# A change to a kernel

A Trainium2 kernel in Tile. Each change is traced through the code before it is run; then its result is given, and at the end why.

## The inputs

From the reference program:

~~~python
D_MODEL = 1024
BATCH = 1
SEQ = 256
DEPTH = 1
DEC_BATCH = 8
DEC_SEQ = 4
PAST_LEN = 256
PAGE_SIZE = 128
HEAD_DIM = 64
N_HEADS_SB = 8
N_HEADS_MOBA = 8
SB_WIDTH = N_HEADS_SB * HEAD_DIM
MOBA_WIDTH = N_HEADS_MOBA * HEAD_DIM
IN_WIDTH = 3 * SB_WIDTH + 3 * MOBA_WIDTH + 2 * D_MODEL
ROPE_DIM = HEAD_DIM // 4
ROPE_THETA = 500000.0
SB_Q_BLOCK = 128
MOBA_BLOCK = 256
MOBA_TOPK = 3
MOBA_Q_CHUNK = 16
N_GROUPS = 4
EXPERTS_PER_GROUP = 4
N_EXPERTS = N_GROUPS * EXPERTS_PER_GROUP
TOP_K_IN_GROUP = 2
D_EXPERT = 256
NORM_EPS = 1e-6
POOL_NUM = 5
POOL_DEN = 4
kernel_name = "stickbreak_moba_hiermoe_decode_step"
_drawn_inputs = setup_inputs
def setup_inputs(seed: int = 0) -> dict:
    key = jax.random.key(seed)
    ks = jax.random.split(key, 24)
    n_pages = PAST_LEN // PAGE_SIZE
    n_phys = (DEC_BATCH * n_pages * POOL_NUM) // POOL_DEN
    f32 = jnp.float32
    nrm = lambda k, shape, scale: jax.random.normal(k, shape, f32) * scale
    pool_shape = (DEPTH, n_phys, PAGE_SIZE, N_HEADS_SB, HEAD_DIM)
    pool_shape_m = (DEPTH, n_phys, PAGE_SIZE, N_HEADS_MOBA, HEAD_DIM)
    perm = jax.random.permutation(ks[6], n_phys)
    page_table = perm[:DEC_BATCH * n_pages].reshape(DEC_BATCH, n_pages).astype(jnp.int32)
    return {
        "x_prompt": nrm(ks[0], (BATCH, SEQ, D_MODEL), 1.0),
        "x_sample": nrm(ks[1], (DEC_BATCH, DEC_SEQ, D_MODEL), 1.0),
        "cache_sb_k": nrm(ks[2], pool_shape, 1.0),
        "cache_sb_v": nrm(ks[3], pool_shape, 1.0),
        "cache_moba_k": nrm(ks[4], pool_shape_m, 1.0),
        "cache_moba_v": nrm(ks[5], pool_shape_m, 1.0),
        "page_table": page_table,
        "g_mix": 1.0 + nrm(ks[7], (DEPTH, D_MODEL), 0.01),
        "w_in": nrm(ks[8], (DEPTH, D_MODEL, IN_WIDTH), D_MODEL ** -0.5),
        "w_proj_sb": nrm(ks[9], (DEPTH, SB_WIDTH, D_MODEL), SB_WIDTH ** -0.5),
        "w_proj_moba": nrm(ks[10], (DEPTH, MOBA_WIDTH, D_MODEL), MOBA_WIDTH ** -0.5),
        "w_out": nrm(ks[11], (DEPTH, D_MODEL, D_MODEL), D_MODEL ** -0.5),
        "g_ffn": 1.0 + nrm(ks[12], (DEPTH, D_MODEL), 0.01),
        "w_router_group": nrm(ks[13], (DEPTH, D_MODEL, N_GROUPS), D_MODEL ** -0.5),
        "b_router_group": nrm(ks[14], (DEPTH, N_GROUPS), 0.01),
        "w_router_expert": nrm(ks[15], (DEPTH, D_MODEL, N_EXPERTS), D_MODEL ** -0.5),
        "b_router_expert": nrm(ks[16], (DEPTH, N_EXPERTS), 0.01),
        "w_expert_gate": nrm(ks[17], (DEPTH, N_EXPERTS, D_MODEL, D_EXPERT), D_MODEL ** -0.5),
        "w_expert_up": nrm(ks[18], (DEPTH, N_EXPERTS, D_MODEL, D_EXPERT), D_MODEL ** -0.5),
        "w_expert_down": nrm(ks[19], (DEPTH, N_EXPERTS, D_EXPERT, D_MODEL), D_EXPERT ** -0.5),
        "g_final": 1.0 + nrm(ks[20], (D_MODEL,), 0.01),
    }
def setup_inputs(seed=0):
    import zlib
    import numpy as np
    out = dict(_drawn_inputs(seed))
    spreads = {}
    factors = {'b_router_expert': 6.313, 'g_final': 5.893}
    for name, (base, spread) in spreads.items():
        noise = np.random.default_rng([zlib.crc32(name.encode()), seed]).standard_normal(out[name].shape)
        drawn = base * np.exp(spread * noise) if base else spread * noise
        out[name] = __import__('jax').numpy.asarray(drawn.astype(out[name].dtype))
    for name, factor in factors.items():
        out[name] = (out[name] * factor).astype(out[name].dtype)
    return out
~~~

## The kernel

This version passes the check below. Parts that the changes do not touch are left out, as marked.

~~~python
from collections import deque
import numpy as np
import concourse.bass as bass
import concourse.tile as tile
from concourse import mybir
F32 = mybir.dt.float32
F32R = mybir.dt.float32r
BF16 = mybir.dt.bfloat16
I32 = mybir.dt.int32
AF = mybir.ActivationFunctionType
ALU = mybir.AluOpType
AX = mybir.AxisListType
PSUM = bass.MemoryType.PSUM
DRAM = bass.MemoryType.DRAM
D = 1024
NP_, NS = 256, 32
NT = NP_ + NS
NB, NQ = 8, 4
NH, HD = 8, 64
PAGE = 128
NPHYS = 20
NE, FE = 16, 256
CAP = 64
EPS = 1e-6
NEG = -1e30
TW = (128, 128, 32)
def const_blob():
    p = np.arange(128)
    cols = {}
    cols["ident"] = np.eye(128)
    cols["strict"] = np.where(p[None, :] < p[:, None], 0.0, NEG)
    cols["incl"] = np.where(p[None, :] <= p[:, None], 0.0, NEG)
    b, q = p // 32, p % 4
    c = np.arange(32)
    for g in range(2):
        same = (c[None, :] // 4) == (b[:, None] + 4 * g)
        cols[f"ns{g}"] = np.where(same & (c[None, :] % 4 < q[:, None]), 0.0, NEG)
        cols[f"ni{g}"] = np.where(same & (c[None, :] % 4 <= q[:, None]), 0.0, NEG)
    half = 8
    inv = np.float32(500000.0) ** (-np.arange(half, dtype=np.float32) / np.float32(half))
    for t in range(3):
        pos = (t * 128 + p if t < 2 else NP_ + p % 4).astype(np.float32)
        ang = (pos[:, None] * inv[None, :].astype(np.float32)).astype(np.float32)
        co, si = np.cos(ang), np.sin(ang)
        cols[f"rope{t}"] = np.concatenate([co, co, -si, si], axis=1)
# ... lines 46 to 58 stand in the diff
        at[k] = (off, off + v.shape[1])
        off += v.shape[1]
        parts.append(v)
# ... lines 62 to 68 stand in the diff
        self.dense = deque()
        self.streams = []
    def spawn(self, gen, delay=0.0):
        self.streams.append([self.now + delay, gen])
    def add(self, gen):
        self.dense.append(gen)
    def step_dense(self):
        while self.dense:
            try:
                self.now += next(self.dense[0])
                return True
            except StopIteration:
                self.dense.popleft()
        return False
    def run(self, drain_dense=True):
        while True:
            for st in self.streams:
                if st[0] <= self.now:
                    try:
                        cost, lat = next(st[1])
                        self.now += cost
                        st[0] = self.now + lat
                    except StopIteration:
                        self.streams.remove(st)
                    break
            else:
                if not self.streams and not drain_dense:
                    return
                if self.step_dense():
                    continue
                if not self.streams:
                    return
                self.now = min(st[0] for st in self.streams)
def build(tc, I, O):
    nc = tc.nc
    V = nc.vector
    mm = nc.tensor.matmul
    cst = tc.alloc_tile_pool(name="cst", bufs=1)
    wp = tc.alloc_tile_pool(name="wp", bufs=3)
    gx = tc.alloc_tile_pool(name="gx", bufs=1)
    at = tc.alloc_tile_pool(name="at", bufs=1)
    ps = tc.alloc_tile_pool(name="ps", bufs=4, space=PSUM)
    dr = tc.alloc_tile_pool(name="dr", bufs=1, space=DRAM)
    order = tc.manual_schedule(engines={mybir.EngineType.PE})
# ... lines 113 to 141 stand in the diff
    newmask = [[bfc[:, 384 + 64 * g + 32 * x:384 + 64 * g + 32 * x + 32] for g in range(2)] for x in range(2)]
    rst1 = cst.tile([128, 128 + NT], F32, name="rst1")
    nc.gpsimd.memset(rst1, 1.0)
    nc.gpsimd.memset(rst1[:, 127:128], 0.0)
    rst, ones = rst1[:, 0:384], rst1[:, 128:128 + NT]
# ... lines 147 to 153 stand in the diff
    def rstd_of(ss, out, n):
        nc.scalar.activation(out, ss, AF.Ln, bias=epst[:n], scale=1.0 / D)
        nc.scalar.activation(out, out, AF.Exp, scale=-0.5)
    xT = gx.tile([128, 8, NT], F32, name="xT")
    xTh = gx.tile([128, 8, NT], F32R, tag="th", name="xTh")
# ... lines 159 to 169 stand in the diff
                nc.tensor.transpose(pv[:, k, :], xsrc[t][:, (4 * kk + k) * 128:(4 * kk + k + 1) * 128], ident[:n, :n])
            ks = slice(4 * kk, 4 * kk + 4)
            nc.scalar.copy(xT[:, ks, cols], pv)
            xg = at.tile([128, 4, 128], F32, tag="KT", name=f"xg{t}_{kk}", bufs=4)
# ... lines 174 to 188 stand in the diff
        V.tensor_scalar_mul(rb8, rb, 0.125)
    raws = {}
    def raw(key, parts):
        if key not in raws:
            t = wp.tile([128, 8, 256], F32, tag="raw", name=f"raw{key}")
            for (k0, k1, src) in parts:
                nc.sync.dma_start(t[:, k0:k1, :], src)
            raws[key] = t
        return raws[key]
    def split(src, name):
        h = wp.tile([128, 8, 128], F32R, tag="wh", name=f"h{name}")
        nc.scalar.copy(h, src)
        l = wp.tile([128, 8, 128], F32R, tag="wl", name=f"l{name}")
        V.tensor_sub(l, src, h.bitcast(F32))
        return h, l
    def held(name, h, l, k0, nk, mh, ml, o):
        for k in range(k0, k0 + nk):
            mm(o, h[:, k, :], mh[:, k, :], start=(k == k0), stop=False)
            mm(o, h[:, k, :], ml[:, k, :], start=False, stop=False)
            mm(o, l[:, k, :], mh[:, k, :], start=False, stop=(k == k0 + nk - 1))
            yield 370.0
    w_in = I["w_in"].rearrange("(k p) c -> p k c", p=128)
    def g1(ct, fin):
        c = ct // 2
        r = raw(f"i{c}", [(0, 8, w_in[:, :, c * 256:(c + 1) * 256])])
        h, l = split(r[:, :, (ct % 2) * 128:(ct % 2) * 128 + 128], f"i{ct}")
        pt = P("mm", f"g{ct}")
        yield from held(f"i{ct}", h, l, 0, 8, xTh, xTl, pt[:, 0:NT])
# ... lines 217 to 220 left out
    for i in range(3):
        t = at.tile([128, 384], F32, name=f"pad{i}")
        nc.gpsimd.memset(t[:, NT:384], 0.0)
        pad.append(t)
# ... lines 225 to 232 left out
    def store(dp, ds, j, nt):
        js = slice(j * 128, (j + 1) * 128)
        nc.sync.dma_start(O[dp].rearrange("(t p) c -> p t c", p=128)[:, :, js], nt[:, 0:2, :])
        nc.sync.dma_start(O[ds][:, js], nt[0:32, 2, :])
    def done(x):
        S[x]["left"] -= 1
        if S[x]["left"] == 0:
            drv.spawn(prompt_attn(x))
            start_sample(x)
    def start_sample(x):
# ... lines 243 to 251 left out
        drv.spawn(sample_attn(x), 2000)
    def to_nat(src, name):
        pt = P("at", f"nt{name}")
        pv = pt[:, 0:384].rearrange("p (t c) -> p t c", t=3)
        for t in range(3):
            nc.tensor.transpose(pv[:, t, :], src[:, t * 128:(t + 1) * 128], ident)
        return pv
    def k_plain(x, j):
        kT = S[x]["kT"]
        pt = P("at", f"ntk{x}{j}")
        pv = pt[:, 0:384].rearrange("p (t c) -> p t c", t=3)
        for t in range(3):
            nc.tensor.transpose(pv[:TW[t], t, :], kT[:, j, t * 128:t * 128 + TW[t]], ident)
        nt = at.tile([128, 3, 128], F32, tag="nat", name=f"nk{x}{j}", bufs=4)
        nc.any.tensor_copy(nt[:, 0:2, :], pv[:, 0:2, :])
        nc.any.tensor_copy(nt[0:32, 2, :], pv[0:32, 2, :])
        store(names[x][0], names[x][2], j, nt)
        done(x)
        yield 270.0, 0.0
    def v_plain(x, j, src):
        pv = to_nat(src, f"v{x}{j}")
        vn = S[x]["vn"][:, :, j * 128:(j + 1) * 128]
        nc.any.tensor_copy(vn, pv)
        store(names[x][1], names[x][3], j, vn)
        done(x)
        yield 330.0, 0.0
    rope_t = cc("rope0")[:, 0:1]
    r0 = AT["rope0"][0]
    rope_t = blob[:, r0:r0 + 96].rearrange("p (t c) -> p t c", t=3)
    def roped(x, j, src, isq):
        pv = to_nat(src, f"r{isq}{j}")
        nt = at.tile([128, 3, 128], F32, tag="nat", name=f"nr{isq}{j}", bufs=4)
        nc.any.tensor_copy(nt, pv)
# ... lines 285 to 287 left out
        G = nc.gpsimd
        G.tensor_mul(a, v[:, :, :, 0:16], rope_t[:, :, None, 0:16].broadcast_to([128, 3, 2, 16]))
        G.tensor_mul(b[:, :, :, 0:8], v[:, :, :, 8:16], rope_t[:, :, None, 16:24].broadcast_to([128, 3, 2, 8]))
        G.tensor_mul(b[:, :, :, 8:16], v[:, :, :, 0:8], rope_t[:, :, None, 24:32].broadcast_to([128, 3, 2, 8]))
# ... lines 292 to 294 left out
        yield 330.0, 2500.0
        pt = P("at", f"rt{isq}{j}")
        for t in range(3):
            n = TW[t]
            nc.tensor.transpose(pt[:, t * 128:t * 128 + n], nt[:n, t, :], ident[:n, :n])
        if isq:
            V.tensor_scalar_mul(S[x]["qT"][:, j, :], pt[:, 0:NT], 0.125)
        else:
            nc.any.tensor_copy(S[x]["kT"][:, j, :], pt[:, 0:NT])
        done(x)
        yield 270.0, 0.0
# ... lines 306 to 337 left out
        t = at.tile([128, 384], F32, tag="t1", name=f"t1{name}", bufs=2)
# ... lines 339 to 343 left out
        V.tensor_tensor_scan(out=t[:, :w][:, ::-1], data0=resets[:, ::-1], data1=s[:, :w][:, ::-1],
                             initial=0.0, op0=ALU.mult, op1=ALU.add)
# ... lines 346 to 359 left out
    def prompt_attn(x):
# ... lines 361 to 377 left out
        for i in range(9):
# ... lines 379 to 386 left out
            wait = max(0.0, t0[h] + lat - drv.now)
            if wait:
                yield 0.0, wait
# ... lines 390 to 395 left out
            if h % 2 == 0:
                po[j] = P("po", f"po{x}{j}")
            mm(po[j][lo:lo + 64, 0:256], vn[:, 0, h * 64:(h + 1) * 64], aT[:, 0:256], start=True, stop=False)
            mm(po[j][lo:lo + 64, 128:256], vn[:, 1, h * 64:(h + 1) * 64], aT[:, 256:384], start=False, stop=True)
            if h % 2 == 1:
                nc.any.tensor_copy(oT[:, 4 * x + j, 0:256], po[j][:, 0:256])
            yield 640.0, 0.0
    def pages(src, b, name):
        t = at.tile([128, 1024], F32, tag="pg", name=name, bufs=5)
        nc.gpsimd.indirect_dma_start(out=t, out_offset=None, in_=src,
                                     in_offset=bass.IndirectOffsetOnAxis(ap=pidx[:, b:b + 1], axis=0),
                                     bounds_check=NPHYS * PAGE // 2 - 1, oob_is_err=False)
        return t.rearrange("p (c d) -> p c d", c=2)
    def sample_attn(x):
        ck, cv = (I["cache_sb_k"], I["cache_sb_v"]) if x == 0 else (I["cache_moba_k"], I["cache_moba_v"])
        kT, vn, Qb = S[x]["kT"], S[x]["vn"], S[x]["Qb"]
        for G in range(2):
            pt = P("ss", f"ss{x}{G}")
            for j in range(4):
                mm(pt[:, 256:NT], Qb[:, j, 4 * G:4 * G + 4, :, :].rearrange("p b h q -> p (b h q)"), kT[:, j, 256:NT],
                   start=(j == 0), stop=False)
            mm(pt[:, 256:NT], identb, newmask[x][G], start=False, stop=True)
            yield 500.0, 0.0
            KT = []
            for bb in range(4):
# ... lines 421 to 423 left out
                for c in range(2):
                    pk = P("at", f"pk{x}{b}{c}")
                    pv = pk.rearrange("p (j t) -> p j t", j=4)
                    for j in range(4):
                        nc.tensor.transpose(pv[:, j, :], kp[:, c, j * 128:(j + 1) * 128], ident)
                    nc.any.tensor_copy(kt[:, :, c::2], pv)
                    yield 440.0, 700.0
                KT.append(kt)
            for j in range(4):
                for bb in range(4):
                    mm(pt[32 * bb:32 * bb + 32, 0:256], Qb[:, j, 4 * G + bb, :, :].rearrange("p h q -> p (h q)"),
                       KT[bb][:, j, :], start=(j == 0), stop=(j == 3))
            yield 1900.0, 0.0
            if x == 0:
                a = soft_sb(pt[:, 0:NT], NT, ones, f"s{x}{G}")
                yield 0.0, 4500.0
            else:
                a = soft_mx(pt, [(0, NT)], f"s{x}{G}")
                yield 0.0, 3000.0
            pa = P("at", f"pas{x}{G}")
            for c in range(2):
                nc.tensor.transpose(pa[:, c * 128:(c + 1) * 128], a[:, c:256:2], ident)
            nc.tensor.transpose(pa[0:32, 256:384], a[:, 256:NT], ident)
            aT = at.tile([128, 384], F32, tag="t3", name=f"aTs{x}{G}", bufs=2)
            nc.any.tensor_copy(aT[:, 0:256], pa[:, 0:256])
            nc.any.tensor_copy(aT[0:32, 256:384], pa[0:32, 256:384])
            yield 330.0, 1200.0
            po = P("at", f"pos{x}{G}")
            mm(po, aT[0:32, 256:384], vn[0:32, 2, :], start=True, stop=False)
            vps = [pages(cv, 4 * G + bb, f"vp{x}{G}{bb}") for bb in range(4)]
            for c in range(2):
                for bb in range(4):
                    mm(po[32 * bb:32 * bb + 32, :], aT[:, c * 128 + 32 * bb:c * 128 + 32 * bb + 32], vps[bb][:, c, :],
                       start=False, stop=(c == 1))
            om = at.tile([128, 512], F32, tag="om", name=f"om{x}{G}")
            V.tensor_mul(om.rearrange("p (h d) -> p h d", d=HD), po.rearrange("p (h d) -> p h d", d=HD),
                         cc("mask8")[:, :, None].broadcast_to([128, 8, HD]))
            yield 2700.0, 1200.0
            pd = P("at", f"pd{x}{G}")
            for j in range(4):
                mm(pd[:, j * 16:(j + 1) * 16], om[:, j * 128:(j + 1) * 128], cc("sel"), start=True, stop=True)
            nc.any.tensor_copy(oT[:, 4 * x:4 * x + 4, 256 + 16 * G:272 + 16 * G],
                               pd[:, 0:64].rearrange("p (j t) -> p j t", j=4))
            yield 430.0, 0.0
# ... lines 468 to 470 left out
    drv.add(g1(4, fin_k0(0)))
    drv.step_dense()
    bcast_rstd()
    for j in range(1, 4):
        drv.add(g1(4 + j, fin_k0(j)))
    for j in range(4):
        drv.add(g1(8 + j, fin_v(0, j)))
    for j in range(4):
        drv.add(g1(j, fin_q0(j)))
    for j in range(4):
        drv.add(g1(16 + j, fin_r(1, j, 0)))
    for j in range(4):
        drv.add(g1(12 + j, fin_r(1, j, 1)))
    for j in range(4):
        drv.add(g1(20 + j, fin_v(1, j)))
    for i in range(16):
        drv.add(g1(24 + i, fin_g(i)))
    drv.run()
    at.release()
    xm = tc.alloc_tile_pool(name="xm", bufs=1, side="right")
    x2 = xm.tile([128, 3, D], F32, name="x2")
    g2b = xm.tile([128, D], F32, name="g2b")
    nc.sync.dma_start(g2b, I["g_ffn"][None, :].broadcast_to([128, D]))
# ... lines 494 to 497 left out
    for x in range(2):
        sl = slice(4 * x, 4 * x + 4)
        nc.scalar.copy(oTh[:, sl, :], oT[:, sl, :])
        V.tensor_sub(oTl[:, sl, :], oT[:, sl, :], oTh[:, sl, :].bitcast(F32))
    wps = I["w_proj_sb"].rearrange("(j p) c -> p j c", p=128)
    wpm = I["w_proj_moba"].rearrange("(j p) c -> p j c", p=128)
    mh, ml = {}, {}
    def proj(ct):
        c = ct // 2
        cs = slice(c * 256, (c + 1) * 256)
        r = raw(f"p{c}", [(0, 4, wps[:, :, cs]), (4, 8, wpm[:, :, cs])])
        h, l = split(r[:, :, (ct % 2) * 128:(ct % 2) * 128 + 128], f"p{ct}")
        for x in range(2):
            pt = P("mm", f"p{ct}{x}")
            yield from held(f"p{ct}{x}", h, l, 4 * x, 4, oTh, oTl, pt[:, 0:NT])
            V.tensor_mul(gates[8 * x + ct], pt[:, 0:NT], gates[8 * x + ct])
        V.tensor_add(gates[ct], gates[ct], gates[8 + ct])
        mh[ct] = gx.tile([128, NT], F32R, tag="g", name=f"mh{ct}", bufs=18)
# ... lines 516 to 532 stand in the diff
        h, l = split(r[:, :, (dt % 2) * 128:(dt % 2) * 128 + 128], f"o{dt}")
        pt = P("mm", f"o{dt}")
        o = pt[:, 0:NT]
        for k in range(8):
            mm(o, h[:, k, :], mh[k], start=(k == 0), stop=False)
            mm(o, h[:, k, :], ml[k], start=False, stop=False)
            mm(o, l[:, k, :], mh[k], start=False, stop=(k == 7))
            yield 370.0
        xt = xm.tile([128, NT], F32, tag="xt", name=f"xt{dt}", bufs=3)
        V.tensor_add(xt, o, xT[:, dt, :])
        drv.spawn(back(dt, xt), 900)
    def back(dt, xt):
# ... lines 545 to 551 stand in the diff
        nc.any.tensor_copy(x2[:, 0:2, ds], pb[:, 0:256].rearrange("p (t c) -> p t c", t=2))
        nc.any.tensor_copy(x2[0:32, 2, ds], pb[0:32, 256:384])
        yield 700.0, 0.0
    for ct in range(8):
        drv.add(proj(ct))
    for dt in range(8):
        drv.add(outp(dt))
    ring = tc.alloc_tile_pool(name="ring", bufs=NRING, side="right")
    drv.run()
    gx.release()
    wp.release()
# ... lines 563 to 568 stand in the diff
        nc.scalar.activation(junk, x2[:n, t, :], AF.Square, accum_out=st[:n, t, 2:3])
# ... lines 570 to 658 stand in the diff
        o = pt[:n, t * 16:(t + 1) * 16]
        for u in range(t):
            mm(o, onesb[:TW[u], :n], OHs[:TW[u], u, :], start=(u == 0), stop=False)
        mm(o, trib[:n, :n], OHs[:n, t, :], start=(t == 0), stop=True)
# ... lines 663 to 713 stand in the diff
    with tc.If(cnt > CAP):
        ov = tc.alloc_tile_pool(name="ov", bufs=1)
        nc.sync.dma_start(cw_d, cw)
        xnT = ov.tile([128, 8, NT], F32, name="xnT")
        for t in range(3):
            n = TW[t]
            xv = xns[t][:n].rearrange("t (p k) -> t k p", k=8)
            for k in range(8):
                pt = P("at", f"ox{t}{k}")
                nc.tensor.transpose(pt[:, 0:n], xv[:, k, :], ident[:n, :n])
                V.tensor_copy(xnT[:, k, t * 128:t * 128 + n], pt[:, 0:n])
        with tc.For_i(0, NE, 1) as e:
            cwe = ov.tile([128, 3], F32, name="cwe")
            nc.sync.dma_start(cwe, cw_d[:, :, bass.ds(e, 1)].rearrange("p t o -> p (t o)"))
            for fk in range(2):
                fs = slice(fk * 128, (fk + 1) * 128)
                wgt = ov.tile([128, 8, 128], F32, name=f"owg{fk}", tag="owg")
                nc.sync.dma_start(wgt, I["w_expert_gate"][bass.ds(e, 1)].rearrange("o (p k) f -> p (o k) f", k=8)[:, :, fs])
                wut = ov.tile([128, 8, 128], F32, name=f"owu{fk}", tag="owu")
                nc.sync.dma_start(wut, I["w_expert_up"][bass.ds(e, 1)].rearrange("o (p k) f -> p (o k) f", k=8)[:, :, fs])
                wdt = ov.tile([128, D], F32, name=f"owd{fk}", tag="owd")
                nc.sync.dma_start(wdt, I["w_expert_down"][bass.ds(e, 1)].rearrange("o f d -> (o f) d")[fs, :])
                for t in range(3):
                    n = TW[t]
                    pg, pu = P("mm", f"opg{fk}{t}"), P("mm", f"opu{fk}{t}")
                    for k in range(8):
                        xx = xnT[:, k, t * 128:t * 128 + n]
                        mm(pg[:n, 0:128], xx, wgt[:, k, :], start=(k == 0), stop=(k == 7))
                        mm(pu[:n, 0:128], xx, wut[:, k, :], start=(k == 0), stop=(k == 7))
                    hh = ov.tile([128, 128], F32, name=f"ohh{fk}{t}", tag="ohh")
                    nc.scalar.activation(hh[:n], pg[:n, 0:128], AF.Silu)
                    V.scalar_tensor_tensor(hh[:n], hh[:n], cwe[:n, t:t + 1], pu[:n, 0:128], op0=ALU.mult, op1=ALU.mult)
                    ph = P("at", f"oph{fk}{t}")
                    nc.tensor.transpose(ph[:, 0:n], hh[:n], ident[:n, :n])
                    hT = ov.tile([128, 128], F32, name=f"ohT{fk}{t}", tag="ohT")
                    V.tensor_copy(hT[:, 0:n], ph[:, 0:n])
                    for c in range(2):
                        pd = P("mm", f"opd{fk}{t}{c}")
                        mm(pd[:n], hT[:, 0:n], wdt[:, c * 512:(c + 1) * 512], start=True, stop=True)
                        V.tensor_add(x2[:n, t, c * 512:(c + 1) * 512], x2[:n, t, c * 512:(c + 1) * 512], pd[:n])
        ov.release()
    rp.release()
    mo = tc.alloc_tile_pool(name="mo", bufs=1)
    nslot = [0]
    def slot_tile(shape, name):
        i = nslot[0] % (NRING + NRING2)
        nslot[0] += 1
        if i < NRING:
            return ring.tile(shape, F32, tag="w", name=name)
        return ring2.tile(shape, F32, tag="w", name=name)
    W = []
    for pr in range(8):
        gu = []
        for i in range(2):
            e = 2 * pr + i
            t = slot_tile([128, 8, 512], f"gu{e}")
            nc.sync.dma_start(t[:, :, 0:256], I["w_expert_gate"][e].rearrange("(p k) f -> p k f", k=8))
            nc.sync.dma_start(t[:, :, 256:512], I["w_expert_up"][e].rearrange("(p k) f -> p k f", k=8))
            gu.append(t)
        wd = slot_tile([128, 2, 2, D], f"wd{pr}")
# ... lines 774 to 839 stand in the diff
        if t < 2:
            nc.sync.dma_start(O["y_prompt"][t * 128:(t + 1) * 128, :], yo)
        else:
            nc.sync.dma_start(O["y_sample"], yo[:32])
    order.__exit__(None, None, None)
    mo.release()
    ring2.release()
    wk.release()
    ring.release()
    xm.release()
    dr.release()
    ps.release()
    cst.release()
_IN_SHAPES = {
    "x_prompt": (NP_, D), "x_sample": (NS, D),
    "cache_sb_k": (NPHYS * PAGE // 2, 1024), "cache_sb_v": (NPHYS * PAGE // 2, 1024),
    "cache_moba_k": (NPHYS * PAGE // 2, 1024), "cache_moba_v": (NPHYS * PAGE // 2, 1024),
    "page_table": (16,), "g_mix": (D,), "w_in": (D, 5120), "w_proj_sb": (512, D), "w_proj_moba": (512, D),
    "w_out": (D, D), "g_ffn": (D,), "w_router_group": (D, 4), "b_router_group": (4,), "w_router_expert": (D, 16),
    "b_router_expert": (16,), "w_expert_gate": (NE, D, FE), "w_expert_up": (NE, D, FE), "w_expert_down": (NE, FE, D),
    "g_final": (D,),
}
_OUT_SHAPES = [
    ("y_prompt", (NP_, D), (1, NP_, D)), ("y_sample", (NS, D), (NB, NQ, D)),
# ... lines 864 to 868 left out
def kernel(**inputs):
# ... lines 870 to 872 left out
    arrays, I, O = {}, {}, {}
    for name, shape in _IN_SHAPES.items():
        arrays[f"in_{name}"] = np.ascontiguousarray(np.asarray(inputs[name]).reshape(shape))
    arrays["in_blob"] = BLOB
    for name, a in arrays.items():
        I[name[3:]] = nc.dram_tensor(name, a.shape, mybir.dt.from_np(a.dtype), kind="ExternalInput").ap()
    for name, shape, _ in _OUT_SHAPES:
        O[name] = nc.dram_tensor(f"out_{name}", shape, F32, kind="ExternalOutput").ap()
    with tile.TileContext(nc, **TC_ARGS) as tc:
        build(tc, I, O)
    r = _run(nc, [arrays], core_ids=[0]).results[0]
    return tuple(np.asarray(r[f"out_{name}"]).reshape(full) for name, _, full in _OUT_SHAPES)
~~~

## The check

Each version is built for the chip and then run in the instruction-level simulator with its race detector on. The run must end, and the outputs must be finite and agree with the reference within bounds. A version can fail by a data race, a semaphore race, a deadlock, NaN or inf, wrong values, a read of memory that it has not written, or a refusal by the build. The simulator fills memory that was never written with NaN and refuses most reads of bytes that still belong to an earlier tile. Tile gives a tile its slot at its first write; tiles of one tag take their slots in the order in which the code first writes them, while other ready work may be reordered; a deadlock over slots is found when the kernel is built.

## Change 1, to the kernel above

~~~diff
--- before.py
+++ after.py
@@ -46,13 +46,11 @@
     cols["mask8"] = (np.arange(8)[None, :] == (p[:, None] % 32) // 4)
     cols["sel"] = (np.arange(16)[None, :] == (b * 4 + q)[:, None])
     cols["tri"] = (p[:, None] < p[None, :])
-    cols["tok"] = np.stack([p, np.zeros(128), p, np.ones(128), p, 2 * np.ones(128)], axis=1)
+    cols["tok"] = np.concatenate([np.stack([p, np.full(128, t), np.ones(128)], axis=1) for t in range(3)], axis=1)
     cols["pid2"] = p[:, None] % 64
-    cols["io4"] = np.tile(np.arange(4)[None, :], (128, 1))
-    cols["io64"] = np.tile(np.arange(64)[None, :], (128, 1))
+    cols["io64"] = np.tile(1 + np.arange(64)[None, :], (128, 1))
     cols["g4"] = np.tile(np.arange(16)[None, :] // 4, (128, 1))
     cols["io16"] = np.tile(np.arange(16)[None, :], (128, 1))
-    cols["base"] = np.tile(64 * np.arange(16)[None, :], (128, 1))
     at, parts, off = {}, [], 0
     for k, v in cols.items():
         v = np.asarray(v, np.float32)
@@ -62,7 +60,7 @@
     return np.ascontiguousarray(np.concatenate(parts, axis=1)), at
 BLOB, AT = const_blob()
 TC_ARGS = {"schedule_with_timeline_sim": True}
-NRING, NRING2 = 4, 4
+NRING, NRING2 = 4, 3
 class Driver:
     def __init__(self):
         self.now = 0.0
@@ -113,29 +111,27 @@
     order.__enter__()
     nc.scalar.preload_act_table_set("natural_log_exp_and_others")
     xn_d = dr.tile([NT, D], F32, name="xn_d")
-    y_d = dr.tile([NE * CAP, D], F32, name="y_d")
     NBUF = {"mm": 2, "at": 4, "ss": 1, "po": 1}
     def P(tag, name):
         return ps.tile([128, 512], F32, tag=tag, name=name, bufs=NBUF[tag])
     drv = Driver()
-    xa = wp.tile([128, 2, D], F32, tag="raw", name="xa")
-    xb = wp.tile([128, 2, D], F32, tag="raw", name="xb")
-    xp = I["x_prompt"].rearrange("(t p) d -> p t d", p=128)
-    nc.sync.dma_start(xa[:, 0, :], xp[:, 0, :])
+    xs = [at.tile([128, D], F32, tag="pg", name=f"xs{t}", bufs=5) for t in range(3)]
     blob = cst.tile([128, BLOB.shape[1]], F32, name="blob")
-    nc.scalar.dma_start(blob, I["blob"])
-    nc.sync.dma_start(xa[:, 1, :], xp[:, 1, :])
-    nc.sync.dma_start(xb[0:32, 0, :], I["x_sample"])
     gmix = cst.tile([128, 8], F32, name="gmix")
-    nc.gpsimd.dma_start(gmix, I["g_mix"].rearrange("(k p) -> p k", p=128))
     ptb = cst.tile([128, 16], I32, name="ptb")
-    nc.gpsimd.dma_start(ptb, I["page_table"][None, :].broadcast_to([128, 16]))
+    nc.sync.dma_start(xs[0], I["x_prompt"][0:128, :])
+    nc.scalar.dma_start(blob[:, 0:128], I["blob"][:, 0:128])
+    nc.sync.dma_start(xs[1], I["x_prompt"][128:256, :])
+    nc.scalar.dma_start(gmix, I["g_mix"].rearrange("(k p) -> p k", p=128))
+    nc.sync.dma_start(xs[2][0:32], I["x_sample"])
+    nc.scalar.dma_start(ptb, I["page_table"][None, :].broadcast_to([128, 16]))
+    nc.scalar.dma_start(blob[:, 128:], I["blob"][:, 128:])
     def cc(name):
         a, b = AT[name]
         return blob[:, a:b]
     ident = cc("ident")
     bfc = cst.tile([128, 128 * 3 + 32 * 4], BF16, name="bfc")
-    V.tensor_copy(bfc, blob[:, AT["ident"][0]:AT["ni1"][1]])
+    nc.gpsimd.tensor_copy(bfc, blob[:, AT["ident"][0]:AT["ni1"][1]])
     identb = bfc[:, 0:128]
     strictb = bfc[:, 128:256]
     inclb = bfc[:, 256:384]
@@ -147,7 +143,7 @@
     pidx = cst.tile([128, NB], I32, name="pidx")
     for g in range(2):
         hs = slice(64 * g, 64 * g + 64)
-        V.tensor_scalar(pidx[hs], ptb[hs, g::2], float(PAGE // 2), cc("pid2")[hs], op0=ALU.mult, op1=ALU.add)
+        nc.gpsimd.tensor_scalar(pidx[hs], ptb[hs, g::2], float(PAGE // 2), cc("pid2")[hs], op0=ALU.mult, op1=ALU.add)
     epst = cst.tile([128, 1], F32, name="epst")
     V.memset(epst, EPS)
     st = cst.tile([128, 3, 4], F32, name="st")
@@ -159,11 +155,11 @@
     xTl = gx.tile([128, 8, NT], F32R, tag="tl", name="xTl")
     rb = cst.tile([128, NT], F32, name="rb")
     rb8 = cst.tile([128, NT], F32, name="rb8")
-    xsrc = [xa[:, 0, :], xa[:, 1, :], xb[0:32, 0, :]]
-    for t in range(3):
-        n = TW[t]
-        cols = slice(t * 128, t * 128 + n)
-        for kk in range(2):
+    xsrc = [xs[0], xs[1], xs[2][0:32]]
+    for kk in range(2):
+        for t in range(3):
+            n = TW[t]
+            cols = slice(t * 128, t * 128 + n)
             pt = P("at", f"xt{t}_{kk}")
             pv = pt[:, 0:4 * n].rearrange("p (k t) -> p k t", k=4)
             for k in range(4):
@@ -174,15 +170,16 @@
             V.tensor_mul(xg[:, :, 0:n], pv, gmix[:, ks, None].broadcast_to([128, 4, n]))
             nc.scalar.copy(xTh[:, ks, cols], xg[:, :, 0:n])
             V.tensor_sub(xTl[:, ks, cols], xg[:, :, 0:n], xTh[:, ks, cols].bitcast(F32))
+    junk = at.tile([128, D], F32, tag="pg", name="junk", bufs=5)
     for t in range(3):
         n = TW[t]
-        nc.scalar.activation(xb[:n, 1, :], xsrc[t], AF.Square, accum_out=st[:n, t, 0:1])
+        nc.scalar.activation(junk[:n], xsrc[t], AF.Square, accum_out=st[:n, t, 0:1])
         rstd_of(st[:n, t, 0:1], st[:n, t, 1:2], n)
     def bcast_rstd():
         pt = P("at", "rb")
         for t in range(3):
             n = TW[t]
-            dg = at.tile([128, 128], F32, tag="om", name=f"dg{t}")
+            dg = at.tile([128, 128], F32, tag="t1", name=f"dg{t}", bufs=2)
             V.tensor_scalar_mul(dg[:n, 0:n], ident[:n, 0:n], st[:n, t, 1:2])
             mm(pt[:, t * 128:t * 128 + n], ones[:n, 0:128], dg[:n, 0:n], start=True, stop=True)
         nc.scalar.copy(rb, pt[:, 0:NT])
@@ -516,17 +513,25 @@
         nc.scalar.copy(mh[ct], gates[ct])
         ml[ct] = gx.tile([128, NT], F32R, tag="g", name=f"ml{ct}", bufs=18)
         V.tensor_sub(ml[ct], gates[ct], mh[ct].bitcast(F32))
-    wr = xm.tile([128, 8, 20], F32, name="wr")
+    wr = xm.tile([128, 8, 24], F32, name="wr")
+    nc.gpsimd.memset(wr, 0.0)
     nc.sync.dma_start(wr[:, :, 0:4], I["w_router_group"].rearrange("(k p) c -> p k c", p=128))
-    nc.sync.dma_start(wr[:, :, 4:20], I["w_router_expert"].rearrange("(k p) c -> p k c", p=128))
+    nc.sync.dma_start(wr[:, :, 8:24], I["w_router_expert"].rearrange("(k p) c -> p k c", p=128))
     gffn = xm.tile([128, 8], F32, name="gffn")
     nc.sync.dma_start(gffn, I["g_ffn"].rearrange("(k p) -> p k", p=128))
-    V.tensor_mul(wr, wr, gffn[:, :, None].broadcast_to([128, 8, 20]))
-    br = xm.tile([128, 20], F32, name="br")
+    V.tensor_mul(wr, wr, gffn[:, :, None].broadcast_to([128, 8, 24]))
+    br = xm.tile([128, 24], F32, name="br")
+    nc.gpsimd.memset(br, NEG)
     nc.sync.dma_start(br[:, 0:4], I["b_router_group"][None, :].broadcast_to([128, 4]))
-    nc.sync.dma_start(br[:, 4:20], I["b_router_expert"][None, :].broadcast_to([128, 16]))
+    nc.sync.dma_start(br[:, 8:24], I["b_router_expert"][None, :].broadcast_to([128, 16]))
     w_out = I["w_out"].rearrange("(k p) c -> p k c", p=128)
     lgp = P("ss", "lgp")
+    trib = xm.tile([128, 128], BF16, name="trib")
+    nc.gpsimd.tensor_copy(trib, cc("tri"))
+    onesb = xm.tile([128, 128], BF16, name="onesb")
+    nc.gpsimd.memset(onesb, 1.0)
+    tokb = xm.tile([128, 3, 3], BF16, name="tokb")
+    nc.gpsimd.tensor_copy(tokb, cc("tok").rearrange("p (t c) -> p t c", c=3))
     def outp(dt):
         c = dt // 2
         r = raw(f"o{c}", [(0, 8, w_out[:, :, c * 256:(c + 1) * 256])])
@@ -545,7 +550,7 @@
         pb = P("at", f"bk{dt}")
         for t in range(3):
             n = TW[t]
-            mm(lgp[:n, t * 20:(t + 1) * 20], xt[:, t * 128:t * 128 + n], wr[:, dt, :],
+            mm(lgp[:n, t * 24:(t + 1) * 24], xt[:, t * 128:t * 128 + n], wr[:, dt, :],
                start=(dt == 0 and t == 0), stop=(dt == 7), skip_group_check=True)
             nc.tensor.transpose(pb[:n, t * 128:(t + 1) * 128], xt[:, t * 128:t * 128 + n], ident)
         ds = slice(dt * 128, (dt + 1) * 128)
@@ -563,6 +568,10 @@
     wk = tc.alloc_tile_pool(name="wk", bufs=1)
     ring2 = tc.alloc_tile_pool(name="ring2", bufs=NRING2)
     rp = tc.alloc_tile_pool(name="rp", bufs=1)
+    ioi = rp.tile([128, 384], I32, name="ioi")
+    nc.gpsimd.iota(ioi, pattern=[[1, 384]], base=0, channel_multiplier=0)
+    io384 = wk.tile([128, 384], F32, name="io384")
+    nc.gpsimd.tensor_copy(io384, ioi)
     gfb = wk.tile([128, D], F32, name="gfb")
     nc.sync.dma_start(gfb, I["g_final"][None, :].broadcast_to([128, D]))
     def sumsq(t, n, junk):
@@ -570,89 +579,39 @@
         rstd_of(st[:n, t, 2:3], st[:n, t, 3:4], n)
         return st[:n, t, 3:4]
     nc.scalar.preload_act_table_set("natural_log_exp_and_others")
-    lg = rp.tile([128, 3, 20], F32, name="lg")
+    lg = rp.tile([128, 3, 24], F32, name="lg")
     V.memset(lg, 0.0)
+    posm = rp.tile([128, 3, 16], F32, name="posm")
+    V.memset(posm, 0.0)
     xns = []
     for t in range(3):
         n = TW[t]
         xn = rp.tile([128, D], F32, name=f"xn{t}")
         xns.append(xn)
         r = sumsq(t, n, xn[:n])
-        V.scalar_tensor_tensor(lg[:n, t, :], lgp[:n, t * 20:(t + 1) * 20], r, br[:n], op0=ALU.mult, op1=ALU.add)
-        V.scalar_tensor_tensor(xn[:n], x2[:n, t, :], r, g2b[:n], op0=ALU.mult, op1=ALU.mult)
-        nc.sync.dma_start(xn_d[t * 128:t * 128 + n, :], xn[:n])
-    def s3(name, *dims):
-        return rp.tile([128, 3, *dims], F32, name=name)
-    def bc(ap, *dims):
-        return ap.broadcast_to([128, 3, *dims])
-    io4 = cc("io4")
-    def first_max(val, mx, name):
-        e = s3(f"e{name}", 4)
-        V.tensor_tensor(e, val, bc(mx[:, :, None], 4), op=ALU.is_equal)
-        c = s3(f"c{name}", 4)
-        V.scalar_tensor_tensor(c, e, -100.0, io4[:, None, :].broadcast_to([128, 3, 4]), op0=ALU.mult, op1=ALU.add)
-        f = s3(f"f{name}")
-        V.tensor_reduce(f, c, axis=AX.X, op=ALU.min)
-        V.tensor_tensor(e, c, bc(f[:, :, None], 4), op=ALU.is_equal)
-        return e
-    gl = lg[:, :, 0:4]
-    gm = s3("gm")
-    V.tensor_reduce(gm, gl, axis=AX.X, op=ALU.max)
-    ge = s3("ge", 4)
-    V.tensor_tensor(ge, gl, bc(gm[:, :, None], 4), op=ALU.subtract)
-    nc.scalar.activation(ge, ge, AF.Exp)
-    gs = s3("gs")
-    V.tensor_reduce(gs, ge, axis=AX.X, op=ALU.add)
-    gp = s3("gp")
-    V.reciprocal(gp, gs)
-    gmx = s3("gmx")
-    V.tensor_reduce(gmx, ge, axis=AX.X, op=ALU.max)
-    goh = first_max(ge, gmx, "g")
-    V.tensor_mul(gp, gp, gmx)
-    el4 = s3("el4", 4, 4)
-    for t in range(3):
-        V.tensor_mul(el4[:, t], lg[:, t, 4:20].rearrange("p (g e) -> p g e", g=4),
-                     goh[:, t, :, None].broadcast_to([128, 4, 4]))
-    el = s3("el", 4)
-    V.tensor_reduce(el, el4.rearrange("p t g e -> p t e g"), axis=AX.X, op=ALU.add)
-    em = s3("em")
-    V.tensor_reduce(em, el, axis=AX.X, op=ALU.max)
-    V.tensor_tensor(el, el, bc(em[:, :, None], 4), op=ALU.subtract)
-    nc.scalar.activation(el, el, AF.Exp)
-    es = s3("es")
-    V.tensor_reduce(es, el, axis=AX.X, op=ALU.add)
-    V.reciprocal(es, es)
-    V.tensor_tensor(el, el, bc(es[:, :, None], 4), op=ALU.mult)
-    p1 = s3("p1")
-    V.tensor_reduce(p1, el, axis=AX.X, op=ALU.max)
-    oh1 = first_max(el, p1, "a")
-    e2 = s3("e2", 4)
-    V.scalar_tensor_tensor(e2, oh1, -4.0, el, op0=ALU.mult, op1=ALU.add)
-    p2 = s3("p2")
-    V.tensor_reduce(p2, e2, axis=AX.X, op=ALU.max)
-    oh2 = first_max(e2, p2, "b")
-    wsum = s3("wsum")
-    V.tensor_add(wsum, p1, p2)
-    V.reciprocal(wsum, wsum)
-    wts = wk.tile([128, 2, 3], F32, name="wts")
-    for i, pp in enumerate((p1, p2)):
-        V.tensor_mul(wts[:, i], gp, pp)
-        V.tensor_mul(wts[:, i], wts[:, i], wsum)
+        V.scalar_tensor_tensor(lg[:n, t, :], lgp[:n, t * 24:(t + 1) * 24], r, br[:n], op0=ALU.mult, op1=ALU.add)
+    def s3(name, *dims, dt=F32):
+        return rp.tile([128, 3, *dims], dt, name=name)
+    U32 = mybir.dt.uint32
+    gv, gi, gif = s3("gv", 8), s3("gi", 8, dt=U32), s3("gif")
+    for t in range(3):
+        V.max(gv[:, t, :], lg[:, t, 0:8])
+        V.max_index(gi[:, t, :], gv[:, t, :], lg[:, t, 0:8])
+    V.tensor_copy(gif, gi[:, :, 0])
+    el, ev, ei, eif = s3("el", 16), s3("ev", 8), s3("ei", 8, dt=U32), s3("eif", 2)
+    for t in range(3):
+        V.tensor_scalar(el[:, t, :], cc("g4"), gif[:, t:t + 1], NEG, op0=ALU.not_equal, op1=ALU.mult)
+    V.tensor_add(el, el, lg[:, :, 8:24])
+    for t in range(3):
+        V.max(ev[:, t, :], el[:, t, :])
+        V.max_index(ei[:, t, :], ev[:, t, :], el[:, t, :])
+    V.tensor_copy(eif, ei[:, :, 0:2])
     OH = [s3("OH0", 16), s3("OH1", 16)]
-    for i, oh in enumerate((oh1, oh2)):
-        for t in range(3):
-            V.tensor_tensor(OH[i][:, t].rearrange("p (g e) -> p g e", g=4),
-                            goh[:, t, :, None].broadcast_to([128, 4, 4]), oh[:, t, None, :].broadcast_to([128, 4, 4]),
-                            op=ALU.mult)
-    OHs = rp.tile([128, 3, 16], BF16, name="OHs")
-    V.tensor_add(OHs, OH[0], OH[1])
-    trib = rp.tile([128, 128], BF16, name="trib")
-    V.tensor_copy(trib, cc("tri"))
-    onesb = rp.tile([128, 128], BF16, name="onesb")
-    V.memset(onesb, 1.0)
-    tokb = rp.tile([128, 3, 2], BF16, name="tokb")
-    V.tensor_copy(tokb, cc("tok").rearrange("p (t c) -> p t c", c=2))
-    pos = s3("pos", 16)
+    OHs = s3("OHs", 16, dt=BF16)
+    for t in range(3):
+        V.tensor_scalar(OH[0][:, t, :], cc("io16"), eif[:, t, 0:1], None, op0=ALU.is_equal)
+    for t in range(3):
+        V.scalar_tensor_tensor(OHs[:, t, :], cc("io16"), eif[:, t, 1:2], OH[0][:, t, :], op0=ALU.is_equal, op1=ALU.add)
     pt = P("mm", "cums")
     for t in range(3):
         n = TW[t]
@@ -663,51 +622,81 @@
     o = pt[:, 48:64]
     for t in range(3):
         mm(o, onesb[:TW[t], :], OHs[:TW[t], t, :], start=(t == 0), stop=(t == 2))
-    V.memset(pos, 0.0)
-    V.tensor_copy(pos[:, 0:2, :], pt[:, 0:32].rearrange("p (t e) -> p t e", t=2))
-    V.tensor_copy(pos[:32, 2, :], pt[:32, 32:48])
+    for t in range(3):
+        n = TW[t]
+        V.scalar_tensor_tensor(posm[:n, t, :], pt[:n, t * 16:(t + 1) * 16], 1.0, OHs[:n, t, :], op0=ALU.add, op1=ALU.mult)
+    BIG = 65536.0
+    onehot = [rp.tile([128, 16, CAP], BF16, name=f"oneh{t}") for t in range(3)]
+    inv = wk.tile([128, 8], I32, name="inv")
+    invf = wk.tile([128, 8], F32, name="invf")
+    i1 = rp.tile([128, 8], F32, name="i1")
+    pi = P("at", "inv")
+    piv = pi[:, 0:24].rearrange("p (r c) -> p r c", c=3)
+    for (e0, e1) in ((0, 4), (4, 16)):
+        for t in range(3):
+            n = TW[t]
+            V.tensor_tensor(onehot[t][:n, e0:e1, :], posm[:n, t, e0:e1, None].broadcast_to([n, e1 - e0, CAP]),
+                            cc("io64")[:n, None, :].broadcast_to([n, e1 - e0, CAP]), op=ALU.is_equal)
+        for pr in range(e0 // 2, e1 // 2):
+            for t in range(3):
+                n = TW[t]
+                mm(piv[:, pr, :], onehot[t][:n, 2 * pr:2 * pr + 2, :].rearrange("p e s -> p (e s)"), tokb[:n, t, :],
+                   start=(t == 0), stop=(t == 2))
+        rs = slice(e0 // 2, e1 // 2)
+        V.tensor_scalar(i1[:, rs], piv[:, rs, 1], 128.0, BIG, op0=ALU.mult, op1=ALU.add)
+        V.scalar_tensor_tensor(i1[:, rs], piv[:, rs, 2], -BIG, i1[:, rs], op0=ALU.mult, op1=ALU.add)
+        V.tensor_add(inv[:, rs], piv[:, rs, 0], i1[:, rs])
+        V.tensor_add(invf[:, rs], piv[:, rs, 0], i1[:, rs])
+        if e0 == 0:
+            for t in range(3):
+                n = TW[t]
+                V.scalar_tensor_tensor(xns[t][:n], x2[:n, t, :], st[:n, t, 3:4], g2b[:n], op0=ALU.mult, op1=ALU.mult)
+                nc.sync.dma_start(xn_d[t * 128:t * 128 + n, :], xns[t][:n])
+    def bc(ap, *dims):
+        return ap.broadcast_to([128, 3, *dims])
+    ge, gs, ee, es, w2 = s3("ge", 4), s3("gs"), s3("ee", 2), s3("es"), s3("w2", 2)
+    V.tensor_tensor(ge, lg[:, :, 0:4], bc(gv[:, :, 0:1], 4), op=ALU.subtract)
+    nc.scalar.activation(ge, ge, AF.Exp)
+    V.tensor_reduce(gs, ge, axis=AX.X, op=ALU.add)
+    V.reciprocal(gs, gs)
+    e4, s4 = s3("e4", 16), s3("s4")
+    V.tensor_tensor(e4, el, bc(ev[:, :, 0:1], 16), op=ALU.subtract)
+    nc.scalar.activation(e4, e4, AF.Exp)
+    V.tensor_reduce(s4, e4, axis=AX.X, op=ALU.add)
+    V.reciprocal(s4, s4)
+    V.tensor_tensor(ee, ev[:, :, 0:2], bc(ev[:, :, 0:1], 2), op=ALU.subtract)
+    nc.scalar.activation(ee, ee, AF.Exp)
+    V.tensor_tensor(ee, ee, bc(s4[:, :, None], 2), op=ALU.mult)
+    V.tensor_reduce(es, ee, axis=AX.X, op=ALU.add)
+    V.reciprocal(es, es)
+    V.tensor_tensor(ee, ee, bc(gs[:, :, None], 2), op=ALU.mult)
+    V.tensor_tensor(w2, ee, bc(es[:, :, None], 2), op=ALU.mult)
+    V.tensor_sub(OH[1], OHs, OH[0])
+    cw, tmp = s3("cw", 16), s3("tmp", 16)
+    V.tensor_tensor(cw, OH[0], bc(w2[:, :, 0:1], 16), op=ALU.mult)
+    V.tensor_tensor(tmp, OH[1], bc(w2[:, :, 1:2], 16), op=ALU.mult)
+    V.tensor_add(cw, cw, tmp)
+    cw3 = s3("cw3", 16, 3, dt=BF16)
+    V.tensor_copy(cw3[:, :, :, 0], cw)
+    V.tensor_sub(tmp, cw, cw3[:, :, :, 0])
+    V.tensor_copy(cw3[:, :, :, 1], tmp)
+    V.tensor_sub(cw3[:, :, :, 2], tmp, cw3[:, :, :, 1])
+    pw = P("at", "pw")
+    pwv = pw[:, 0:48].rearrange("p (r c) -> p r c", c=6)
+    for pr in range(8):
+        for t in range(3):
+            n = TW[t]
+            mm(pwv[:, pr, :], onehot[t][:n, 2 * pr:2 * pr + 2, :].rearrange("p e s -> p (e s)"),
+               cw3[:n, t, 2 * pr:2 * pr + 2, :].rearrange("p e c -> p (e c)"), start=(t == 0), stop=(t == 2))
+    wsl = wk.tile([128, 8], F32, name="wsl")
+    for i in range(2):
+        V.tensor_reduce(wsl[64 * i:64 * i + 64, :], pwv[64 * i:64 * i + 64, :, 3 * i:3 * i + 3], axis=AX.X, op=ALU.add)
     mxc = rp.tile([128, 1], F32, name="mxc")
     V.tensor_reduce(mxc, pt[:, 48:64], axis=AX.X, op=ALU.max)
     mxi = rp.tile([128, 1], I32, name="mxi")
     V.tensor_copy(mxi, mxc)
-    slot = wk.tile([128, 2, 3], I32, name="slot")
-    pb = s3("pb", 16)
     over = s3("over", 16)
-    V.tensor_scalar(over, pos, float(CAP), None, op0=ALU.is_ge)
-    V.tensor_tensor(pb, pos, cc("base")[:, None, :].broadcast_to([128, 3, 16]), op=ALU.add)
-    V.scalar_tensor_tensor(pb, over, 1.0e6, pb, op0=ALU.mult, op1=ALU.add)
-    tmp = s3("tmp", 16)
-    sl_f = rp.tile([128, 2, 3], F32, name="sl_f")
-    for i in range(2):
-        V.tensor_mul(tmp, OH[i], pb)
-        V.tensor_reduce(sl_f[:, i], tmp, axis=AX.X, op=ALU.add)
-    V.tensor_copy(slot, sl_f)
-    posm = s3("posm", 16)
-    ohf = s3("ohf", 16)
-    V.tensor_add(ohf, OH[0], OH[1])
-    V.scalar_tensor_tensor(posm, pos, 1.0, ohf, op0=ALU.add, op1=ALU.mult)
-    V.tensor_scalar_add(posm, posm, -1.0)
-    onehot = []
-    for t in range(3):
-        oh = rp.tile([128, 16, CAP], BF16, name=f"oneh{t}")
-        n = TW[t]
-        V.tensor_tensor(oh[:n], posm[:n, t, :, None].broadcast_to([n, 16, CAP]),
-                        cc("io64")[:n, None, :].broadcast_to([n, 16, CAP]), op=ALU.is_equal)
-        onehot.append(oh)
-    pt = P("mm", "inv")
-    for pr in range(8):
-        for t in range(3):
-            n = TW[t]
-            mm(pt[:, 2 * pr:2 * pr + 2], onehot[t][:n, 2 * pr:2 * pr + 2, :].rearrange("p e s -> p (e s)"), tokb[:n, t, :],
-               start=(t == 0), stop=(t == 2))
-    inv2 = rp.tile([128, 8, 2], F32, name="inv2")
-    V.tensor_copy(inv2, pt[:, 0:16].rearrange("p (r c) -> p r c", c=2))
-    inv = wk.tile([128, 8], I32, name="inv")
-    V.scalar_tensor_tensor(inv, inv2[:, :, 1], 128.0, inv2[:, :, 0], op0=ALU.mult, op1=ALU.add)
-    cw = rp.tile([128, 3, 16], F32, name="cw")
-    V.tensor_tensor(cw, OH[0], bc(wts[:, 0, :, None], 16), op=ALU.mult)
-    V.tensor_tensor(tmp, OH[1], bc(wts[:, 1, :, None], 16), op=ALU.mult)
-    V.tensor_add(cw, cw, tmp)
+    V.tensor_scalar(over, posm, float(CAP) + 0.5, None, op0=ALU.is_ge)
     V.tensor_mul(cw, cw, over)
     cw_d = dr.tile([128, 3, NE], F32, name="cw_d")
     cnt = nc.values_load(mxi[0:1, 0:1], min_val=0, max_val=NT)
@@ -774,66 +763,83 @@
         for i in range(2):
             nc.sync.dma_start(wd[:, i], I["w_expert_down"][2 * pr + i].rearrange("(p k) d -> p k d", k=2))
         W.append((gu, wd))
-    hid = {}
-    def up(pr):
-        gu = W[pr][0]
-        xe = mo.tile([128, D], F32, tag="xe", name=f"xe{pr}", bufs=2)
-        nc.gpsimd.indirect_dma_start(out=xe, out_offset=None, in_=xn_d[:, :],
+    xes = [mo.tile([128, D], F32, name=f"xe{i}") for i in range(2)]
+    for i in range(2):
+        nc.gpsimd.memset(xes[i], 0.0)
+    xeTs = {}
+    def fetch(pr):
+        nc.gpsimd.indirect_dma_start(out=xes[pr % 2], out_offset=None, in_=xn_d[:, :],
                                      in_offset=bass.IndirectOffsetOnAxis(ap=inv[:, pr:pr + 1], axis=0),
                                      bounds_check=NT - 1, oob_is_err=False)
+    def turn(pr):
         xeT = mo.tile([128, 8, 128], F32, tag="xeT", name=f"xeT{pr}", bufs=2)
-        xv = xe.rearrange("t (p k) -> t k p", k=8)
+        xv = xes[pr % 2].rearrange("t (p k) -> t k p", k=8)
         for kk in range(2):
             pt = P("at", f"xe{pr}{kk}")
             pv = pt.rearrange("p (k t) -> p k t", k=4)
             for k in range(4):
                 nc.tensor.transpose(pv[:, k, :], xv[:, 4 * kk + k, :], ident)
             nc.any.tensor_copy(xeT[:, 4 * kk:4 * kk + 4, :], pv)
+        xeTs[pr] = xeT
+    def up(pr):
+        gu = W[pr][0]
         pt = P("mm", f"gu{pr}")
         for k in range(8):
             for i in range(2):
-                mm(pt[64 * i:64 * i + 64, :], xeT[:, k, 64 * i:64 * i + 64], gu[i][:, k, :], start=(k == 0), stop=(k == 7))
+                mm(pt[64 * i:64 * i + 64, :], xeTs[pr][:, k, 64 * i:64 * i + 64], gu[i][:, k, :],
+                   start=(k == 0), stop=(k == 7))
+            if k == 3 and pr < 7:
+                if pr < 6:
+                    fetch(pr + 2)
+                turn(pr + 1)
+            yield 920.0
         h = mo.tile([128, 256], F32, tag="h", name=f"h{pr}", bufs=2)
         nc.scalar.activation(h, pt[:, 0:256], AF.Silu)
         V.tensor_mul(h, h, pt[:, 256:512])
-        hid[pr] = h
-    def down(pr):
+        drv.spawn(down(pr, h), 1500)
+    def down(pr, h):
         wd = W[pr][1]
-        h = hid[pr]
         ph = P("at", f"ph{pr}")
         hv = h.rearrange("t (p k) -> t k p", k=2)
         for k in range(2):
             nc.tensor.transpose(ph[:, k * 128:(k + 1) * 128], hv[:, k, :], ident)
         hT = mo.tile([128, 2, 128], F32, tag="hT", name=f"hT{pr}", bufs=2)
         nc.any.tensor_copy(hT, ph[:, 0:256].rearrange("p (k t) -> p k t", k=2))
-        ye = mo.tile([128, D], F32, tag="ye", name=f"ye{pr}", bufs=2)
+        PT = mo.tile([128, 384], F32R, tag="PT", name=f"PT{pr}", bufs=2)
+        V.tensor_scalar(PT, io384, invf[:, pr:pr + 1], None, op0=ALU.is_equal)
+        yield 220.0, 700.0
+        ys = []
         for c in range(2):
             pd = P("at", f"pd{pr}{c}")
             for k in range(2):
                 for i in range(2):
                     mm(pd[64 * i:64 * i + 64, :], hT[:, k, 64 * i:64 * i + 64], wd[:, i, k, c * 512:(c + 1) * 512],
                        start=(k == 0), stop=(k == 1))
-            nc.any.tensor_copy(ye[:, c * 512:(c + 1) * 512], pd)
-        nc.sync.dma_start(y_d[pr * 128:(pr + 1) * 128, :], ye)
-    up(0)
-    for pr in range(1, 8):
-        up(pr)
-        down(pr - 1)
-    down(7)
+            yh = mo.tile([128, 512], F32R, tag="yh", name=f"yh{pr}{c}", bufs=4)
+            nc.scalar.activation(yh, pd, AF.Copy, scale=wsl[:, pr:pr + 1])
+            yl = mo.tile([128, 512], F32R, tag="yl", name=f"yl{pr}{c}", bufs=4)
+            V.scalar_tensor_tensor(yl, pd, wsl[:, pr:pr + 1], yh.bitcast(F32), op0=ALU.mult, op1=ALU.subtract)
+            ys.append((yh, yl))
+            yield 1850.0, 0.0
+        yield 0.0, 1200.0
+        for t in range(3):
+            n = TW[t]
+            for c in range(2):
+                pq = P("at", f"pq{pr}{t}{c}")
+                mm(pq, PT[:, t * 128:(t + 1) * 128], ys[c][0], start=True, stop=False)
+                mm(pq, PT[:, t * 128:(t + 1) * 128], ys[c][1], start=False, stop=True)
+                cs = slice(c * 512, (c + 1) * 512)
+                V.tensor_add(x2[:n, t, cs], x2[:n, t, cs], pq[:n])
+                yield 430.0, 300.0
+    fetch(0)
+    fetch(1)
+    turn(0)
+    for pr in range(8):
+        drv.add(up(pr))
+    drv.run()
     nc.scalar.preload_act_table_set("natural_log_exp_and_others")
-    gs_ = {}
-    for t in range(3):
-        for i in range(2):
-            gs_[t, i] = mo.tile([128, D], F32, tag=("xe", "xeT", "ye")[t], name=f"gath{t}{i}", bufs=2)
-            V.memset(gs_[t, i][:TW[t]], 0.0)
     for t in range(3):
         n = TW[t]
-        for i in range(2):
-            g = gs_[t, i]
-            nc.gpsimd.indirect_dma_start(out=g[:n], out_offset=None, in_=y_d[:, :],
-                                         in_offset=bass.IndirectOffsetOnAxis(ap=slot[:n, i, t:t + 1], axis=0),
-                                         bounds_check=NE * CAP - 1, oob_is_err=False)
-            V.scalar_tensor_tensor(x2[:n, t, :], g[:n], wts[:n, i, t:t + 1], x2[:n, t, :], op0=ALU.mult, op1=ALU.add)
         yo = mo.tile([128, D], F32, tag="yo", name=f"yo{t}", bufs=2)
         r = sumsq(t, n, yo[:n])
         V.scalar_tensor_tensor(yo[:n], x2[:n, t, :], r, gfb[:n], op0=ALU.mult, op1=ALU.mult)
~~~

### Trace

1. Hunks in order.
- Constants: `tok` becomes 9 columns (p, t, 1); `io64` counts 1..64; `io4`, `base` go. `NRING2` 4 to 3.
- Input loads: `y_d` goes; `xs[t]` and `junk` take tag `pg` (bufs 5); `blob` arrives in two DMAs; `gmix`, `ptb` move to the scalar queue; `bfc`, `pidx` move to GpSimd.
- Transpose loop: `kk` outside `t`. `dg` moves to tag `t1`, bufs 2.
- Router operands: `wr`, `br`, `lgp`, `lg` widen from 20 to 24 columns; `trib`, `onesb`, `tokb` move to `xm`.
- New `ioi`, `io384`; routing by `V.max`/`V.max_index`; `posm`, `onehot`, `inv`, `invf`, `cw3`, `wsl`; PSUM tiles `inv`, `pw` (tag `at`), `cums` (tag `mm`).
- Experts: fixed `xes`, `fetch`/`turn`/`up`/`down` under the driver; the result is scattered by matmul with `PT` into `x2`; the final gathers go.

2. Tag `pg`. `xs0..2` and `junk` are 4 KiB each, like the page tiles, and fill 4 of 5 slots. Their last readers are the transposes and the Squares, which need no page. `xs[2]` is written on `[0:32]` and read as `xs[2][0:32]`. `ident` is `blob[:, 0:128]`, the first DMA. The slots free before sample attention.

3. `dg` in `t1`: three tiles, two slots; `dg2` waits for the matmul on `dg0`, which is earlier in PE order. `bcast_rstd()` is traced before any attention `t1` tile.

4. GpSimd moves. `bfc` and `pidx` have SBUF operands only, so the PSUM ban is not touched. `pidx` is at most 19·64+63 = 1279, equal to `bounds_check`.

5. Padded router columns. `wr` is zeroed, then columns 0:4 and 8:24 are loaded, so logits 4:8 are 0·r + NEG. `V.max` on `lg[:, t, 0:8]` therefore picks among the four groups. `lgp` uses 72 columns of one bank; `start` is set only at dt 0, t 0, over 128 partitions. The Trainium skill, "PSUM — Partial Sum Buffer", allows this: later groups on disjoint columns find clear bits and overwrite.

6. Rows 32..127 of t = 2. `V.memset(lg, 0.0)` leaves eight equal values there. Whichever index results, `el` is 0 or NEG, exponentials are 1 or 0, sums are finite; if the index matches no group, all are NEG, the difference is 0 and exp is 1. These rows enter matmuls nowhere (`[:n]`), and `posm` is 0 there, so `over` is 0.

7. Expert choice. `el` = NEG outside the group plus the logits; top two of 16 lie in the group. `OHs` = onehot(e1)+onehot(e0), `OH[1] = OHs - OH[0]`. `w2` = p_i·gs/(p0+p1), with `gs` = 1/Σexp, the top group's probability. This equals the removed `gp·pp·wsum`.

8. Slots. `posm` = (pos+1)·OHs; `io64` = 1..64, so position 0 maps to slot 0, position 63 to slot 63, 0 to none. Overflow: `posm` ≥ 64.5 means pos ≥ 64, as before. `piv[:, pr]` = (p, t, 1) for a filled slot: i1 = 128t+65536−65536, `inv` = p+128t ≤ 287. An empty slot gives 65536. Groups in `pi` run one after another; a later `start` clears bits, not data, and the first-half reads are ordered by bank tracking.

9. Empty slots. `inv` = 65536 exceeds `bounds_check=NT - 1` with `oob_is_err=False`. The rows of `xes` were set by `nc.gpsimd.memset(xes[i], 0.0)`, so they hold zero or an earlier token, finite. `wsl` there is 0, and `PT` has no match since `io384` < 384. Nothing unwritten is read.

10. `wsl`. `pwv[:, pr]` is [128, 6] = onehot(two experts)ᵀ · cw3(two experts × 3 parts). Partitions 0:64 belong to expert 2pr and take columns 0:3; 64:128 take 3:6. The reduce selects exactly those. `cw3` is built before `V.tensor_mul(cw, cw, over)`, so it holds full weights. The strided bf16 writes are SBUF, element-aligned. `cums` is still read at `mxc`; no other `mm` tile is taken meanwhile.

11. `xn_d`. Written for 128+128+32 rows inside the `e0 == 0` pass, after `sumsq` used `xn` as scratch and before the `If` and `fetch(0)`; the fetch reads the DRAM pool tile whole, a tracked dependency. `xns` precedes any update of `x2`.

12. Does `fetch(pr + 2)` overwrite data still needed? Order: fetch 0, fetch 1, turn 0; in up(0) at k = 3: fetch(2) into `xes[0]`, already read by turn(0); turn(1) reads `xes[1]`. up(3): fetch(5) into `xes[1]`, turn(4) reads `xes[0]`, filled in up(2). up(6): no fetch, turn(7) reads `xes[1]` from up(5). The parity never collides. `xeT` alternates two slots; xeT(pr+1) needs up(pr−1) finished, earlier on PE.

13. Weight ring, 7 slots. Tile 3pr, 3pr+1 are `gu`, 3pr+2 is `wd`; tile i reuses i−7. Tile 7 (second `gu` of pair 2) needs up(0); tile 8 (wd2) needs up(0); tile 9 (first `gu` of pair 3) needs down(0)'s `pd` matmuls; tile 12 (pair 4) needs wd1. Does down(pr) precede up(pr+3) on PE? down spawns 1500 after up ends; its `pd` matmuls follow at about +2500 to +6400, while up(pr+1) alone costs 7360. They land inside up(pr+1). Within each ring's tag the loads take their slots in index order, a reused slot being freed by an earlier pair; the `xn_d` stores need no weight tile. No cycle.

14. Overlapping downs. down(pr) costs 220+3700+2580 beside up's 7360; its waits are filled by dense steps, so its last `pq` falls near the end of up(pr+1) or in up(pr+2). `PT`, `hT`, `h` with 2 slots and `yh`/`yl` with 4 are blocked only if down(pr) is still open when down(pr+2) starts, a whole round later. `at` PSUM tiles are each read in the step that writes them.

15. Scatter. `mm(pq, PT[:, t*128:...], ys)` is float32r with 128 output partitions, N = 512; tokens 288..383 match nothing and `pq[:n]` is read. `yl` takes one PSUM tensor input; scalar reads `pd` before vector, which needs `yh`. Whether the builder accepts a `tensor_scalar` float32r output or `max_index` into uint32 is not shown; the Trainium skill does not say.

16. Space, in KiB. `mo`: xes 8, xeT 8, h 2, hT 2, PT 3, yh 8, yl 8, yo 8 = 47, against about 36 before; `ring2` drops 16, `io384` adds 1.5. The net falls. `xm` grows by about 0.7; `at` does not grow. That phase's total cannot be formed.

17. No fault was followed to a failure. The riskiest new access is `turn` reading `xes` rows skipped by the gather, closed by the `memset(xes[i], 0.0)` line; next is the 7-slot ring, closed in step 13. Builder acceptance of the new operands stays the open risk. The forecast is a pass.

Verdict before the run: it passes the check (chance of passing: 66 in 100).

### Result

The version passed the check.

## Why change 1 passed

A near version read memory that it had not written, or went out of bounds:

~~~text
RuntimeError: Attempt to read data for sbuf tensor posm_3399 (id: 391) accessed memory that's potentially conflicting with
  - oTl_2658 (line 494, 
~~~

From that version to this one:

~~~diff
--- before.py
+++ after.py
@@ -582,4 +582,6 @@
     lg = rp.tile([128, 3, 24], F32, name="lg")
     V.memset(lg, 0.0)
+    posm = rp.tile([128, 3, 16], F32, name="posm")
+    V.memset(posm, 0.0)
     xns = []
     for t in range(3):
@@ -621,5 +623,4 @@
     for t in range(3):
         mm(o, onesb[:TW[t], :], OHs[:TW[t], t, :], start=(t == 0), stop=(t == 2))
-    posm = s3("posm", 16)
     for t in range(3):
         n = TW[t]
~~~

The easiest place to break is `posm` on partitions 32..127 of `t` = 2. Its computing write is `V.scalar_tensor_tensor(posm[:n, t, :], ...)` with `n = TW[t]` and `TW = (128, 128, 32)`. That leaves 96 partitions × 16 floats, 64 bytes per partition, unwritten. The `onehot` reads stay inside `[:n]`, but `V.tensor_scalar(over, posm, float(CAP) + 0.5, None, op0=ALU.is_ge)` reads the whole [128, 3, 16] tile.

`V.memset(posm, 0.0)`, placed right after the allocation, writes all of it first. Those rows then give `over` = 0, because 0 is below 64.5.

The near version allocated `posm = s3("posm", 16)` with no memset. Its message names `posm_3399` conflicting with `oTl_2658`. The pools `at`, `gx` and `wp` are released before `rp` is allocated; the lines that allocate `oTl` are left out, but by the message the unwritten bytes still belonged to it. The message as printed does not name the instruction; every line from the allocation of `rp` to its release is printed, and the `over` read is the only read of `posm` beyond `[:n]`. Before the change, `V.memset(pos, 0.0)` guarded the same rows, and `posm` was computed whole from `pos`.

The deciding rule comes from the message and the check: most reads of bytes still owned by an earlier tile are refused. The ranges come from the code. On the chip this was not run. By the code, stale `over` rows there only scale `cw` rows that the overflow branch skips with `cwe[:n, t:t + 1]`.

The trace in hindsight. Step 6 decided it: "`posm` is 0 there, so `over` is 0". It never quoted `V.memset(posm, 0.0)`, and step 17 ranked `xes` and the ring above it.

Step 13 is false in "at about +2500 to +6400". Counted from the end of up(0), with no other stream open, down(0) starts at +1840 after two 920 steps, and its `pd` groups issue at +2980 and +4830, ending at +6680. down(1) to down(6) start later still, behind the last `pq` steps of the down before. The `pd` groups still fall inside up(pr+1), so the conclusion stands.

Step 3 rested on left-out attention lines for the order of `t1` tiles. Step 16 left a phase's total unformed; `at` is released before `xm` is allocated, so those two never share a phase. The pass settles space, slot deadlock and step 15's doubt about the float32r `PT` and uint32 `max_index` outputs, for the build and simulator only.

To carry over. When a rewrite fills a tile only on `[:n]` partitions of a short last block, list every read of that tile and check that each whole-tile read is preceded by a write covering the remaining partitions, above all in a pool allocated after another pool's release.
